# A change to a kernel

A Trainium2 kernel in raw Bass. Each change is traced through the code before it is run; then its result is given, and at the end why.

## The inputs

From the reference program:

~~~python
D_MODEL = 1024
BATCH = 1
SEQ = 256
DEPTH = 2
D_MLSTM = D_MODEL
N_MLSTM_HEADS = 4
MLSTM_HEAD_DIM = D_MLSTM // N_MLSTM_HEADS
D_CONV = D_MODEL
N_CONV_GROUPS = 8
D_MIX = D_MLSTM + D_CONV
D_IN_PROJ = 2 * D_MLSTM + 2 * D_CONV
MLSTM_CONV_K = 4
CONFORMER_CONV_K = 31
CHUNK = 128
D_FF = 4 * D_MODEL
N_ADA = 6
EPS = 1e-6
DEPTH_2 = 1
MEM_LEN = 256
RMS_EPS = 1e-6
NEG_INF = -1e30
FORCE = 1e6
POOL_WINDOWS = (2, 4, 8, 16)
POOL_GROUPS = len(POOL_WINDOWS)
POOL_GROUP_DIM = D_MODEL // 8
POOL_WIDTH = POOL_GROUPS * POOL_GROUP_DIM
NSA_HEADS = 16
NSA_KV_HEADS = 4
NSA_GROUP = NSA_HEADS // NSA_KV_HEADS
HEAD_DIM = 64
NSA_WIDTH = NSA_HEADS * HEAD_DIM
KV_WIDTH = NSA_KV_HEADS * HEAD_DIM
CMP_LEN = 32
CMP_STRIDE = 16
SEL_BLOCK = 64
N_SELECT = 16
WINDOW = 512
NSA_Q_BLOCK = 64
X_HEADS = 4
X_HEAD_DIM = 128
X_WIDTH = X_HEADS * X_HEAD_DIM
N_BUCKETS = 32
MAX_DISTANCE = 128
PEER_HEADS = 8
N_KEYS = 128
N_EXPERTS = N_KEYS * N_KEYS
PEER_QDIM = 256
PEER_HALF = PEER_QDIM // 2
def setup_inputs(seed=0):
    out = dict(first_inputs(seed))
    for name, value in second_inputs(seed + 1).items():
        if name != "x":
            out[name + "_2"] = value
    return out
def setup_inputs(seed=0):
    import zlib
    import numpy as np
    out = dict(_drawn_inputs(seed))
    spreads = {}
    factors = {'b_conv_m': 5.224,
     'g_mh': 3.716,
     'b_dw': 3.966,
     'g_cn': 2.967,
     'b_cn': 8.0,
     'pe_k_2': 64.0,
     'g_mem_2': 8.0,
     'g_ffn_2': 5.874,
     'rel_bias_2': 3.061,
     'pool_scale_2': 3.895}
    for name, (base, spread) in spreads.items():
        noise = np.random.default_rng([zlib.crc32(name.encode()), seed]).standard_normal(out[name].shape)
        drawn = base * np.exp(spread * noise) if base else spread * noise
        out[name] = __import__('jax').numpy.asarray(drawn.astype(out[name].dtype))
    for name, factor in factors.items():
        out[name] = (out[name] * factor).astype(out[name].dtype)
    return out
~~~

## The kernel

This version passes the check below. Parts that the changes do not touch are left out, as marked.

~~~python
from contextlib import ExitStack
import concourse.bass as bass
import numpy as np
from concourse import mybir
ALU = mybir.AluOpType
ACT = mybir.ActivationFunctionType
AX = mybir.AxisListType
F32 = mybir.dt.float32
U32 = mybir.dt.uint32
P = 128
T = 256
D = 1024
CT = D // P
# ... lines 14 to 16 left out
FF = 4 * D
# ... lines 18 to 21 left out
SLOT = 2048
# ... lines 23 to 30 left out
B_CONV_M, G_MH, B_DW, G_CN, B_CN = 80, 88, 96, 104, 112
# ... lines 32 to 36 left out
NCMP = (T - CMP_LEN) // CMP_STRIDE + 1
# ... lines 38 to 40 left out
PH, TOPK = 8, 16
# ... lines 42 to 45 left out
SLOTS = 2 * PH * TOPK
SINGLES = SLOTS - 8
GROUPS = [(m, BATCH) for m in range(0, SINGLES, BATCH)] + [(m, 1) for m in range(SINGLES, SLOTS)]
WEIGHED = {n: [] for n in range(SLOTS)}
# ... lines 50 to 52 left out
QUERY_AT = {h: 2 * TOPK * (h - AHEAD) + (8 if h > AHEAD else 20) if h >= AHEAD else 0 for h in range(1, PH)}
SCORES_AT = {h: QUERY_AT[h] + (10 if h >= AHEAD else 6) for h in range(1, PH)}
RETRIEVED = {u: [TOPK * (u - AHEAD) + k for k in (3, 7, 11)] for u in range(4, 2 * PH)} | {1: [4, 5, 6], 2: [13, 15, 17], 3: [22, 26, 30]}
# ... lines 56 to 83 left out
def job_columns(a, name, l, j):
# ... lines 85 to 90 left out
    if name in ("q0", "q1", "q2", "q3"):
        starts = [512 + 256 * int(name[1]) + HD * (r + 2 * hf) for r in range(2) for hf in range(2)]
# ... lines 93 to 112 left out
def lay_out(a):
# ... lines 114 to 117 left out
    ada = np.concatenate([a["w_ada"][l].T for l in range(DEPTH)]).reshape(DEPTH * ADA_TILES, P, D)
    out["ada_first"] = ada[:ADA_FIRST].reshape(2, PAIRS, P, D).transpose(1, 2, 0, 3)
    out["ada_rest"] = ada[ADA_FIRST:].reshape(-1, 2, P, D).transpose(0, 2, 1, 3)
# ... lines 121 to 132 left out
        for lo in (0, HD):
# ... lines 134 to 160 left out
def build_program(nc, a, out):
    ctx = ExitStack()
    with ctx:
# ... lines 164 to 181 left out
        ada_in = cut(2048 * ADA_BUFS).rearrange("p (b m d) -> p b m d", b=ADA_BUFS, d=D)
# ... lines 183 to 211 left out
        h_tok = piece(8192, 2048).rearrange("p (s d) -> p s d", s=2)
# ... lines 213 to 216 left out
        uv = [piece(lo, 2 * D) for lo in (4096, 6144, 14336, 16384, 18432, 22528, 12288, 20480, 24576, 10240, 26624)]
# ... lines 218 to 222 left out
        row_square = tmp[:, 2:4, :].rearrange("p c t -> p (c t)")
        aside = sb("aside", [P, SLOT + D])
        memT = aside[:, 0:SLOT].rearrange("p (c t) -> p c t", t=T)
        kxT = aside[:, SLOT:SLOT + D].rearrange("p (c t) -> p c t", t=T)
        g_fin = aside[:, SLOT:SLOT + D]
# ... lines 228 to 232 left out
        def small_piece(lo, n, rows=P):
# ... lines 234 to 260 left out
        ada_first = region[:, 0:16384].rearrange("p (j m d) -> p j m d", j=PAIRS, d=D)
# ... lines 262 to 284 left out
        mstat = sb("mstat", [P, 2, 2])
        warm = sb("warm", [P, 1])
        top_v = small_piece(0, 64).rearrange("p (c k) -> p c k", k=TOPK)
        top_i = small_piece(64, 64).bitcast(U32).rearrange("p (c k) -> p c k", k=TOPK)
        top_f = small_piece(128, 64).rearrange("p (c k) -> p c k", k=TOPK)
        best = small_piece(192, 32).rearrange("p (c k) -> p c k", k=TOPK)
        pos = small_piece(224, 32).bitcast(U32).rearrange("p (c k) -> p c k", k=TOPK)
# ... lines 292 to 296 left out
        gate = small_piece(704, 256).rearrange("p (u k) -> p u k", k=TOPK)
        gsum = sb("gsum", [P, 2 * PH])
        v_mean = gsum[:, 8:16]
        dots = small_piece(960, 256).rearrange("p (u k) -> p u k", k=TOPK)
        wgt = small_piece(1216, 256).rearrange("p (u k) -> p u k", k=TOPK)
        query_late = [aside[:, 0:SLOT], first[:, 0:SLOT], small_piece(1536, SLOT)]
        iota16 = sb("iota16", [P, TOPK])
        bias_dram = nc.dram_tensor("bias_dram", (P, NH, 512), F32, kind="Internal").ap()
        pj = [ctx.enter_context(nc.psum_tensor(f"pj{i}", [P, 2, T], F32)) for i in range(2)]
        st = ctx.enter_context(nc.psum_tensor("st", [P, CT, T], F32))
        ms = [ctx.enter_context(nc.psum_tensor(f"ms{i}", [P, 2, T], F32)) for i in range(2)]
        sems = {}
        def sem(name):
            if name not in sems:
                sems[name] = ctx.enter_context(nc.semaphore(name))
            return sems[name]
# ... lines 313 to 330 left out
                elif name[:7] == "nsa_out":
                    MERGE_BANKS.append(banks % 2)
                    banks += 1
                else:
                    banks += 2 if name == "mix" else 1
                if k == 0:
                    banks += 1 if g == "x" else 2 * (s + 1)
            banks += 1
        MERGE_BANKS += [(banks + k) % 2 for k in range(4)]
        block = ctx.enter_context(nc.Block())
        @block.sync
        def _(sp):
            sp.dma_start(c_act, a["c"].partition_broadcast(P)).then_inc(sem("c_in"), 16)
            n = 0
            for what in EARLY:
                if what == "x":
                    sp.dma_start(xT[:, :, :], a["x_cols"]).then_inc(sem("x_in"), 16)
                elif what == "cols":
                    sp.dma_start(pc[:, :, :], a["cols"]).then_inc(sem("params_in"), 16)
                elif what == "ring":
                    sp.dma_start(ring[:, n, :], a["ring_w"][n]).then_inc(ring_full[n], 16)
                    n += 1
                else:
                    j = int(what[3:])
                    sp.dma_start(ada_first[:, j], a["ada_first"][j]).then_inc(sem(f"ada_first{j}"), 16)
            sp.wait_ge(sem("ada_used"), ADA_FIRST - 2)
            sp.dma_start(memtok, a["mem_2"][0].rearrange("(s p) d -> p s d", p=P)).then_inc(sem("mem_in"), 16)
            sp.dma_start(pc2[:, :], a["cols2"]).then_inc(sem("params2_in"), 16)
            sp.dma_start(pe_T[:, :, :], a["pe_cols"]).then_inc(sem("params2_in"), 16)
            def load_layer(l):
                if l:
                    sp.wait_ge(sem("head_done"), H * l)
                sp.dma_start(wqkv[:, :, :, :], a["wqkv"][l]).then_inc(sem("wqkv_in"), 16)
                sp.dma_start(wg[:, :, :], a["wg"][l]).then_inc(sem("wg_in"), 16)
                sp.wait_ge(sem("x_spread"), 2 * l + 1)
                sp.dma_start(wvT, a["wvT"][l].rearrange("p (c d) -> p c d", d=DH)).then_inc(sem("wg_in"), 16)
                sp.dma_start(bg[0:2 * H, :], a["b_gates"][l].rearrange("(g o) -> g o", o=1)).then_inc(sem("wg_in"), 16)
            for n, (name, l, j) in enumerate(jobs):
                if n >= RING:
                    sp.wait_ge(sem("slot_used"), n - RING + 1)
                    sp.dma_start(ring[:, n % RING, :], a["ring_w"][n]).then_inc(ring_full[n % RING], 16)
                if name == "w_in" and j == 3:
                    load_layer(l)
                elif name == "gm0":
                    sp.dma_start(query_late[0], a["query_late"][0]).then_inc(sem("late_in"), 16)
                elif name == "gm2":
                    sp.wait_ge(sem("x_ready"), 2 * DEPTH * CT)
                    sp.dma_start(query_late[1], a["query_late"][1]).then_inc(sem("late_in"), 16)
                elif name == "x_out1":
                    sp.wait_ge(sem("scores_kept"), 2 * G)
                    sp.wait_ge(sem("mix_kept"), 1)
                    sp.dma_start(query_late[2], a["query_late"][2]).then_inc(sem("late_in"), 16)
            sp.wait_ge(sem("scores_kept"), len(UNITS))
# ... lines 384 to 390 stand in the diff
        def _(pool):
            nc.gpsimd.memset(ident[:, :], 0.0).then_inc(sem("pool_c"), 1)
            nc.gpsimd.memset(causal[:, :, :], 0.0).then_inc(sem("pool_c"), 1)
            nc.gpsimd.memset(pick[:, :, :], 0.0).then_inc(sem("pool_c"), 1)
            nc.gpsimd.memset(to_row[:, :, :], 0.0)
            nc.gpsimd.memset(bg[:, :], 0.0)
            nc.gpsimd.memset(ones[:, :], 1.0)
            nc.gpsimd.memset(vwide[:, :], 0.0)
            nc.gpsimd.memset(eps_col[:, :], EPS)
            nc.gpsimd.memset(tiny_col[:, :], 1e-36)
            nc.gpsimd.memset(rows_at[:, :], 0.0)
            nc.gpsimd.memset(zrow[:, :], 0.0).then_inc(sem("pool_c"), 1)
            pool.wait_ge(sem("pool_c"), 4)
            nc.gpsimd.affine_select(out=ident[:, :], in_=ident[:, :], compare_op=ALU.not_equal, fill=1.0, base=0,
                                    pattern=[[-1, P]], channel_multiplier=1)
            nc.gpsimd.affine_select(out=causal[:, :, :], in_=causal[:, :, :], compare_op=ALU.is_ge, fill=NEG, base=0,
                                    pattern=[[-P, 2], [1, T]], channel_multiplier=-1)
            nc.gpsimd.affine_select(out=to_row[:, 0:CT - 1, :], in_=to_row[:, 0:CT - 1, :], compare_op=ALU.not_equal, fill=1.0, base=0,
                                    pattern=[[1, CT - 1], [-1, CT]], channel_multiplier=0)
            nc.gpsimd.affine_select(out=rows_at.rearrange("p (q c) -> p q c", q=2), in_=rows_at.rearrange("p (q c) -> p q c", q=2),
                                    compare_op=ALU.not_equal, fill=1.0, base=0, pattern=[[-1, 2], [-2, 32]], channel_multiplier=1)
            for n, at in enumerate((0, 40, 80, 120)):
                pool.wait_ge(sem("pool_c"), 4 + n)
                nc.gpsimd.affine_select(out=fold[:, :], in_=fold[:, :], compare_op=ALU.not_equal, fill=1.0, base=-at,
                                        pattern=[[-1, 2 * H]], channel_multiplier=1).then_inc(sem("pool_c"), 1)
            for n in range(4):
                i = nc.gpsimd.affine_select(out=pick[:, :, :], in_=pick[:, :, :], compare_op=ALU.not_equal, fill=1.0, base=-32 * n,
                                            pattern=[[-1, H], [0, P]], channel_multiplier=1)
                if n < 3:
                    i.then_inc(sem("pool_c"), 1)
                    pool.wait_ge(sem("pool_c"), 9 + n)
            i.then_inc(sem("consts"), 1)
            nc.gpsimd.memset(has[:, :], 1.0).then_inc(sem("pool_c"), 1)
            pool.wait_ge(sem("pool_c"), 12)
            nc.gpsimd.affine_select(out=has[:, :], in_=has[:, :], compare_op=ALU.is_ge, fill=0.0, base=-(CMP_LEN - 1),
                                    pattern=[[0, 1]], channel_multiplier=1)
            nc.gpsimd.iota(iota16[:, :], pattern=[[1, TOPK]], base=0, channel_multiplier=0,
                           allow_small_or_imprecise_dtypes=True).then_inc(sem("pool_c"), 1)
            pool.wait_ge(sem(f"ada_first{PAIRS - 1}"), 16)
            for n in range((DEPTH * ADA_TILES - ADA_FIRST) // 2):
                if n >= ADA_BUFS:
                    pool.wait_ge(sem("ada_used"), ADA_FIRST + 2 * (n - ADA_BUFS + 1))
                pool.dma_start(ada_in[:, n % ADA_BUFS], a["ada_rest"][n]).then_inc(sem(f"ada_full{n % ADA_BUFS}"), 16)
            pool.wait_ge(sem("head_done"), H * DEPTH)
            pool.dma_start(onehot[0:N_BUCKETS, :], a["onehot"]).then_inc(sem("bias_in"), 16)
            pool.dma_start(rel[0:N_BUCKETS, :], a["rel_bias_2"]).then_inc(sem("bias_in"), 16)
            pool.wait_ge(sem("mix_ready"), DEPTH * CT)
            pool.dma_start(wgn[:, :, :], a["wgn"]).then_inc(sem("wgn_in"), 16)
            pool.dma_start(wcmp[0], a["wcmp"][0]).then_inc(sem("wcmp_in"), 16)
            pool.wait_ge(sem("bias_rows"), 2)
            pool.dma_start(bias_dram.rearrange("p h u -> h p u"), bias_w[0:NH, :].unsqueeze(1).broadcast_to([NH, P, 512])).then_inc(sem("bias_out"), 16)
            pool.wait_ge(sem("bias_out"), 16)
            for s in range(2):
                n = P * (s + 1)
# ... lines 445 to 460 left out
            for n in range(2 * PH * TOPK):
                if n == 0 or n == 8:
                    pool.wait_ge(sem("ids_ready"), n // 8 + 1)
                elif n % TOPK == 0:
                    pool.wait_ge(sem("ids_ready"), n // TOPK + 2)
# ... lines 466 to 471 left out
                if n >= NBUF:
                    pool.wait_ge(sem("v_used"), n - NBUF + 1)
                if n >= SLOTS - 2:
# ... lines 475 to 480 left out
            for hf in range(2):
                for n in range(SLOTS - 2, SLOTS):
                    pool.wait_ge(sem("v_used"), n - NBUF + (3 if hf else 1))
                    i = 2 * hf + n % 2
                    nc.gpsimd.indirect_dma_start(
                        out=uv[n % NBUF][:, D * hf:D * hf + D], out_offset=None, in_=halves,
                        in_offset=bass.IndirectOffsetOnAxis(ap=half_ids[:, i:i + 1], axis=0)).then_inc(sem(f"uv_row{n % NBUF + 2 * hf}"), 16)
        @block.tensor
        def _(pe):
# ... lines 490 to 840 left out
            for m in range(2):
# ... lines 842 to 846 left out
                if m == 0:
                    pe.wait_ge(sem("cmp_kept"), 1)
                    for n in range(2):
                        lo, hi = 32 * n, 32 * n + 2 * NCMP
                        t = nc.tensor.transpose(ms[1 - n][:, 0, lo:hi], cmp_rows[lo:hi, :], ident[lo:hi, lo:hi])
# ... lines 852 to 884 left out
            acc = st.rearrange("p c t -> p (c t)").rearrange("p (s d) -> p s d", s=2)
            def turn_residual(s):
                pe.wait_ge(sem("scores_kept"), 8 + 2 * (1 - s))
                for c in range(CT):
                    i = nc.tensor.matmul(acc[:, s, P * c:P * c + P], xT[:, c, P * s:P * s + P], ident[:, :], start=(c % 4 == 0), stop=False)
# ... lines 890 to 906 left out
            def values(u):
# ... lines 908 to 919 left out
                halves = [b[HD * hf:HD * hf + HD, 0, :].rearrange("p (a t) -> p a t", a=2) for hf in range(2)]
                for m in range(2):
                    for j in range(s + 1):
                        for hf, o in enumerate(halves):
                            nc.tensor.matmul(o, v2[:, m, j, HD * g:HD * g + HD], probsT[:, m, j, hf:R:2, :], start=(m == 0 and j == 0), stop=False)
                for hf, o in enumerate(halves):
                    i = nc.tensor.matmul(o, vc[0:nb, gp, lo:lo + HD], pcmpT[0:nb, hf:R:2, :], start=False, stop=True)
# ... lines 927 to 962 left out
            def mix_out(s, count):
                nonlocal mixed_out
                for n in range(mixed_out, mixed_out + count):
# ... lines 966 to 968 left out
                    i = nc.tensor.matmul(acc[:, s, 256 * j:256 * j + 256], merged[:, k, P * s:P * s + P], w_o[j][:, k, :], start=False, stop=(j % 2 == 1 and k == CT - 1))
# ... lines 970 to 972 left out
            def open_sums(s):
                pe.wait_ge(sem("tok_ready"), 3 * s + 2)
                pe.wait_ge(sem("x_tok_kept"), s + 1)
                for hf in range(2):
                    i = nc.tensor.matmul(acc[:, s, 512 * hf:512 * hf + 512], ident[:, :], x_tok[:, s, 512 * hf:512 * hf + 512], start=True, stop=False)
                i.then_inc(sem("sums_open"), 1)
            def to_channels(s):
                for hf in range(2):
                    pe.wait_ge(sem("tok_ready"), 3 * s + hf + 1)
                    b = take_bank().rearrange("p a t -> p (a t)")
                    for c in range(4):
                        i = nc.tensor.transpose(b[:, P * c:P * c + P], h_tok[:, s, 512 * hf + P * c:512 * hf + P * c + P], ident[:, :])
                    i.then_inc(sem("tok_turned"), 1)
                    if s == 0 and hf == 0:
# ... lines 987 to 1035 left out
            for m in range(2 * PH * TOPK):
                u, k = divmod(m, TOPK)
# ... lines 1038 to 1043 left out
                if m >= SLOTS - 2:
                    pe.wait_ge(sem(f"uv_row{m % NBUF + 2}"), 16 * (m // NBUF + 1))
                for hf in range(2):
                    i = nc.tensor.matmul(acc[:, u % 2, 512 * hf:512 * hf + 512], diag[:, m % NDIAG, :], uv[m % NBUF][:, D + 512 * hf:D + 512 * hf + 512],
                                         start=False, stop=(u >= 2 * PH - 2 and k == TOPK - 1))
                    if m == SLOTS - 1 and hf == 0:
                        i.then_inc(sem("v_used"), 1)
                i.then_inc(sem("v_used"), 1)
        @block.scalar
        def _(act):
            steps = 0
            def link(i):
                nonlocal steps
                steps += 1
                i.then_inc(sem("act_step"), 1)
                act.wait_ge(sem("act_step"), steps)
# ... lines 1060 to 1063 left out
            def std_x():
# ... lines 1065 to 1067 left out
                nc.scalar.activation(x_inv, x_pos, ACT.Sqrt, bias=eps_col[:, 0:1], scale=1.0 / D).then_inc(sem("x_std"), 1)
            def norm_pair(n):
                act.wait_ge(sem("sums_kept"), n + 1)
                nc.scalar.activation(y_inv, y_sum, ACT.Sqrt, bias=eps_col[:, 0:1], scale=1.0 / D).then_inc(sem("y_std"), 1)
                act.wait_ge(sem("y_inv_ready"), n + 1)
                for s in range(2):
                    i = nc.scalar.activation(y_diag[:, P * s:P * s + P], ident[:, :], ACT.Copy, scale=y_inv[:, s:s + 1])
# ... lines 1075 to 1079 left out
            for c in range(CT):
                nc.scalar.activation(tmp[:, c, :], xT[:, c, :], ACT.Square).then_inc(sem("x_squared"), 1)
# ... lines 1082 to 1106 left out
            def drain_y(l, which, c, job, other=None):
# ... lines 1108 to 1111 left out
                nc.scalar.activation(y[:, c, :], src, ACT.Copy, scale=mod_scale[:, l, which, c:c + 1]).then_inc(sem("y_kept"), 1)
                if c > 1:
                    act.wait_ge(sem("y_summed"), CT * n + c)
                nc.scalar.activation(y_sq if c else y_acc, src, ACT.Square).then_inc(sem("proj_drained"), 1)
                bank += 1
                act.wait_ge(sem("y_kept"), CT * n + c + 1)
                nc.scalar.activation(yg_sq if c else yg_acc, y[:, c, :], ACT.Square).then_inc(sem("y_squared"), 1)
            def drain_u(l, js, other=None):
                for j in js:
                    drain(U[:, 2 * j:2 * j + 2, :], ACT.Sigmoid if j >= 12 or 4 <= j < 8 else ACT.Copy, job=("w_in", l, j), other=other)
# ... lines 1122 to 1126 left out
            for l in range(DEPTH):
# ... lines 1128 to 1133 left out
                else:
                    drain_u(l, W_IN_ORDER[:4])
                    act.wait_ge(sem("mem_in"), 16)
                    for t in range(2):
                        link(nc.scalar.activation(mem_square, memtok[:, t, :], ACT.Square, accum_out=mstat[:, 0, t:t + 1]))
                    nc.scalar.activation(mstat[:, 1, :], mstat[:, 0, :], ACT.Sqrt, bias=eps_col[:, 0:1], scale=1.0 / D).then_inc(sem("mem_std"), 1)
                    drain_u(l, W_IN_ORDER[4:8])
                    act.wait_ge(sem("mem_scaled"), 1)
                    for t in range(2):
                        i = nc.scalar.activation(memtok[:, t, :], memtok[:, t, :], ACT.Copy, scale=mstat[:, 1, t:t + 1])
# ... lines 1144 to 1147 left out
                    for m in range(CT):
                        i = nc.scalar.activation(memT[:, m, :], st[:, m, :], ACT.Copy, scale=pc2[:, G_MEM2 + m:G_MEM2 + m + 1])
                    i.then_inc(sem("memT_ready"), 1)
                for hp in range(2):
                    for s in range(2):
                        qkv += 1
                        act.wait_ge(sem("qkv_made"), qkv)
                        for h in (2 * hp, 2 * hp + 1):
                            i = nc.scalar.activation(vtok[:, s, DH * h:DH * h + DH], pj[bank % 2][:, h % 2, :], ACT.Identity, accum_out=v_mean[:, H * s + h:H * s + h + 1])
# ... lines 1157 to 1160 left out
                link(nc.scalar.activation(v_mean, v_mean, ACT.Copy, scale=-1.0 / DH))
# ... lines 1162 to 1164 left out
                for h in range(H):
# ... lines 1166 to 1171 left out
                    if h:
                        drain(qT[:, 2 * h - 2:2 * h, :], ACT.Copy)
                drain(qT[:, 6:8, :], ACT.Copy)
                for h in range(H):
                    drain(kT[:, 2 * h:2 * h + 2, :], ACT.Copy)
# ... lines 1177 to 1180 left out
                link(nc.scalar.activation(fgr[:, 0, :], ms[0][0:H, 1, :], ACT.Copy))
                link(nc.scalar.activation(fgr[:, 1, :], fgr[:, 0, :], ACT.Abs))
                link(nc.scalar.activation(fgr[:, 1, :], fgr[:, 1, :], ACT.Exp, scale=-1.0))
# ... lines 1184 to 1192 left out
                nc.scalar.activation(en_rows, st[0:64, 5, :], ACT.Exp, scale=-1.0)
                for h in range(H):
# ... lines 1195 to 1199 left out
                    nc.scalar.activation(qT[:, 2 * h:2 * h + 2, :], st[:, 6:8, :], ACT.Square).then_inc(sem("hm_squared"), 1)
# ... lines 1201 to 1204 left out
                nc.scalar.activation(vrow, st[0:64, 2, :], ACT.Sqrt, bias=tiny_col[0:64, 0:1], scale=1.0 / DH).then_inc(sem("var_std"), 1)
                keep_mem("memv0" if l else "memk0", l, ms[1][:, 0, :]).then_inc(sem("mem_kept"), 1)
                for b in range(4):
                    act.wait_ge(sem("gn_centred"), 4 * l + b + 1)
                    nc.scalar.activation(tmp[:, 2 * b:2 * b + 2, :], U[:, 16 + 2 * b:18 + 2 * b, :], ACT.Square).then_inc(sem("gn_squared"), 1)
                act.wait_ge(sem("var_made"), 2 * l + 2)
                nc.scalar.activation(vwide[:, :], ms[0][:, 0, :], ACT.Sqrt, bias=eps_col[:, 0:1], scale=1.0 / P).then_inc(sem("var_std"), 1)
                for c in range(CT):
                    if c % 2 == 0:
                        act.wait_ge(sem("gn_scaled"), 4 * l + c // 2 + 1)
                    nc.scalar.activation(U[:, 16 + c, :], U[:, 16 + c, :], ACT.Silu, bias=pc[:, l, B_CN + c:B_CN + c + 1],
                                         scale=pc[:, l, G_CN + c:G_CN + c + 1]).then_inc(sem("mix_ready"), 1)
# ... lines 1217 to 1223 left out
                for j in range(16):
# ... lines 1225 to 1227 left out
                    nc.scalar.activation(link_dst, link_dst, ACT.Square).then_inc(sem("proj_drained"), 1)
# ... lines 1229 to 1236 left out
            def drain2(dst, name, func=ACT.Copy, shape=None):
# ... lines 1238 to 1247 left out
            def keep_keys(m, name):
                nonlocal bank
                act.wait_ge(sem("slot_used"), job_at[(name, 2, 0)] + 1)
                for hf in range(2):
                    lo = HD * hf
                    i = nc.scalar.copy(k2T[m][lo:lo + HD, hf:G:2, :], pj[bank_of()][lo:lo + HD, :, :])
# ... lines 1254 to 1260 left out
            act.sem_inc(sem("cmpT_kept"), 1)
# ... lines 1262 to 1274 left out
            for hf in range(2):
                lo = HD * hf
                nc.scalar.copy(cmpk[lo:lo + HD, hf:G:2, :], ms[1][lo:lo + HD, 0, 0:2 * NCMP].rearrange("p (g c) -> p g c", g=2))
# ... lines 1278 to 1286 left out
            def keep_fill(name):
# ... lines 1288 to 1291 left out
                elif name == "mix":
                    for m in range(2):
                        act.wait_ge(sem("mixed"), m + 1)
                        for k in range(2):
                            c = 2 * m + k
                            i = nc.scalar.activation(poolT[:, c, :], pj[bank_of()][:, k, :], ACT.Copy, scale=pc2[:, POOL_SC2 + c:POOL_SC2 + c + 1])
# ... lines 1298 to 1300 left out
                    act.sem_inc(sem("mix_kept"), 1)
# ... lines 1302 to 1305 left out
                else:
                    j = int(name[4:])
                    drain2(poolT[:, 2 * j:2 * j + 2, :], name)
                    if j == 1:
                        act.wait_ge(sem("proj_drained"), bank)
                        act.sem_inc(sem("pool_kept"), 1)
            def exponentials(u):
# ... lines 1313 to 1316 left out
                if g == "x":
                    for h in range(XH):
                        i = nc.scalar.activation(pb[:, 0, h, :], pb[:, 0, h, :], ACT.Exp, bias=sv[:, 0, 1, h:h + 1], accum_out=sv[:, 1, 1, h:h + 1])
                else:
                    nb = NCMP if s else NCMP // 2
                    for r in range(R):
                        nc.scalar.activation(pcmp[:, u % 2, r, 0:nb], pcmp[:, u % 2, r, 0:nb], ACT.Exp, bias=sv[:, 0, 0, r:r + 1], accum_out=sv[:, 1, 0, r:r + 1])
                        for m in range(2):
                            i = nc.scalar.activation(pb[:, m, r, 0:n], pb[:, m, r, 0:n], ACT.Exp, bias=sv[:, 0, 1 + m, r:r + 1], accum_out=sv[:, 1, 1 + m, r:r + 1])
                i.then_inc(sem("exp_done"), 1)
            exponentials(0)
            for u, (g, s) in enumerate(UNITS):
# ... lines 1329 to 1347 left out
                act.sem_inc(sem("turned_kept"), 1)
# ... lines 1349 to 1361 left out
                act.sem_inc(sem("o_kept"), 1)
            merged_banks += 4
            nc.scalar.activation(warm[:, :], eps_col[:, :], ACT.Sqrt)
            acc = st.rearrange("p c t -> p (c t)").rearrange("p (s d) -> p s d", s=2)
            def keep_query(j):
# ... lines 1367 to 1370 left out
                act.sem_inc(sem("proj_drained"), 1)
# ... lines 1372 to 1375 left out
            def gate_exp(u):
                act.wait_ge(sem("best_ready"), u + 1)
                if u < 2:
                    act.wait_ge(sem("tok_ready"), 3 * u + 3)
                nc.scalar.activation(gate[:, u, :], gate[:, u, :], ACT.Exp, scale=row_inv[:, u % 2:u % 2 + 1], accum_out=gsum[:, u:u + 1])
            def weigh(g):
                first, size = GROUPS[g]
                u, k = divmod(first, TOPK)
                act.wait_ge(sem("u_used"), first + size)
                nc.scalar.activation(wgt[:, u, k:k + size], dots[:, u, k:k + size], ACT.Gelu, scale=row_inv[:, u % 2:u % 2 + 1]).then_inc(sem("gelu_done"), 1)
            def diagonals(g):
                first, size = GROUPS[g]
                act.wait_ge(sem("wgt_ready"), g + 1)
                for m in range(first, first + size):
                    u, k = divmod(m, TOPK)
                    if m >= NDIAG:
                        act.wait_ge(sem("v_used"), m - NDIAG + 1)
                    nc.scalar.activation(diag[:, m % NDIAG, :], ident[:, :], ACT.Copy, scale=wgt[:, u, k:k + 1]).then_inc(sem("diag_ready"), 1)
            for s in range(2):
                act.wait_ge(sem("acc_made"), s + 1)
                link(nc.scalar.activation(row_square, acc[:, s, 512:D], ACT.Square, accum_out=mstat[:, 1, s:s + 1]))
                act.sem_inc(sem("row_std"), 1)
                for hf in range(2):
                    act.wait_ge(sem("tok_turned"), 2 * s + hf + 1)
                    nc.scalar.copy(hT[:, 4 * hf:4 * hf + 4, P * s:P * s + P], pj[bank_of()][:, :, :].rearrange("p a t -> p (a t)").rearrange("p (c t) -> p c t", t=P)).then_inc(sem("hp_ready"), 1)
                    act.wait_ge(sem("hp_ready"), 2 * s + hf + 1)
                    act.sem_inc(sem("proj_drained"), 1)
                    bank += 1
                act.wait_ge(sem("tok_ready"), 3 * s + 2)
                link(nc.scalar.activation(row_square, acc[:, s, 0:512], ACT.Square, accum_out=mstat[:, 0, s:s + 1]))
                link(nc.scalar.activation(mstat[:, 1, s:s + 1], mstat[:, 1, s:s + 1], ACT.Identity, bias=eps_col[:, 0:1], scale=1.0 / D))
                nc.scalar.activation(mstat[:, 1, s:s + 1], mstat[:, 0, s:s + 1], ACT.Sqrt, bias=mstat[:, 1, s:s + 1], scale=1.0 / D).then_inc(sem("row_std"), 1)
                if s:
                    gate_exp(0)
                act.wait_ge(sem("x_turned"), 2)
                nc.scalar.copy(x_tok[:, s, :], acc[:, s, :]).then_inc(sem("x_tok_kept"), 1)
                if s:
                    weigh(0)
                act.wait_ge(sem("query0_made"), s + 1)
                nc.scalar.copy(qpT[:, 0:2, P * s:P * s + P], pj[bank_of()][:, :, 0:P]).then_inc(sem("qp_kept"), 1)
                act.wait_ge(sem("qp_kept"), s + 1)
                act.sem_inc(sem("proj_drained"), 1)
                bank += 1
            act.wait_ge(sem("sub_scores"), 2)
            nc.scalar.copy(s_sb[:, 0, 2:4, :], ms[0][:, 1, :].rearrange("p (q t) -> p q t", q=2)).then_inc(sem("sub_scores_kept"), 1)
            def final_std(s):
                act.wait_ge(sem("v_used"), (2 * PH - 1 + s) * TOPK)
                link(nc.scalar.activation(h_tok[:, s, :], acc[:, s, :], ACT.Square, accum_out=mstat[:, 0, s:s + 1]))
                nc.scalar.activation(mstat[:, 1, s:s + 1], mstat[:, 0, s:s + 1], ACT.Sqrt, bias=eps_col[:, 0:1], scale=1.0 / D).then_inc(sem("row_std"), 1)
            for u in range(2 * PH):
                if u:
                    gate_exp(u)
                for g, (first, size) in enumerate(GROUPS):
                    if first // TOPK != u:
                        continue
                    if g:
                        weigh(g)
                    diagonals(g)
                    for head in range(1, PH):
                        if first + size == QUERY_AT[head] + 6:
                            keep_query(head)
                        elif first + size == (SCORES_AT[head] + 2) // 2 * 2:
                            keep_scores(head)
                    if u == 2 * PH - 1 and (first + size) % TOPK == 6:
                        final_std(0)
# ... lines 1441 to 1451 stand in the diff
            invs = 0
            def count(i):
                nonlocal steps
                steps += 1
                i.then_inc(sem("dve_step"), 1)
                return steps
            def link(i):
                dve.wait_ge(sem("dve_step"), count(i))
            def link_to(i, name, value):
                i.then_inc(sem(name), 1)
                dve.wait_ge(sem(name), value)
            def keep_x_sum():
                nonlocal invs
                invs += 1
                link_to(nc.vector.tensor_scalar(x_pos, x_sum, 0.0, None, ALU.max), "x_sum_kept", invs)
            def invert_x():
                dve.wait_ge(sem("x_std"), invs)
                link(nc.vector.reciprocal(x_inv, x_inv))
                for s in range(2):
                    i = nc.vector.tensor_scalar(x_diag[:, P * s:P * s + P], ident[:, :], x_inv[:, s:s + 1], None, ALU.mult)
                i.then_inc(sem("x_diag_ready"), 1)
            def over_channels(t):
                return t.unsqueeze(1).broadcast_to([P, CT, T])
            def col(l, at, c):
                return pc[:, l, at + c:at + c + 1]
            def pre_norm(l, which, c):
                if c == 0:
                    dve.wait_ge(sem("x_spread"), 2 * l + which + 1)
                nc.vector.scalar_tensor_tensor(hT[:, c, :], xT[:, c, :], mod_scale[:, l, which, c:c + 1], ms[1][:, 0, :],
                                               ALU.mult, ALU.mult).then_inc(sem("h_scaled"), 1)
            def gain_norm_mix(c):
                if c == 0:
                    dve.wait_ge(sem("x_spread"), 2 * DEPTH + 1)
                nc.vector.scalar_tensor_tensor(hT[:, c, :], xT[:, c, :], pc2[:, G_MIX2 + c:G_MIX2 + c + 1], ms[1][:, 0, :],
                                               ALU.mult, ALU.mult).then_inc(sem("h_ready"), 1)
            def sum_pair(n, between=None):
                for c in range(CT):
                    dve.wait_ge(sem("y_kept"), CT * n + c + 1)
                    if c:
                        dve.wait_ge(sem("y_summed"), CT * n + c)
                    i = nc.vector.tensor_tensor(xy if c else xy_acc, xT[:, c, :], y[:, c, :], ALU.mult)
                    if 0 < c < CT - 1:
                        made = count(i)
                        dve.wait_ge(sem("y_squared"), CT * n + c + 1)
                        nc.vector.tensor_tensor(y_acc, y_acc, y_sq, ALU.add)
                        nc.vector.tensor_tensor(yg_acc, yg_acc, yg_sq, ALU.add)
                        dve.wait_ge(sem("dve_step"), made)
                        i = nc.vector.tensor_tensor(xy_acc, xy_acc, xy, ALU.add)
                    i.then_inc(sem("y_summed"), 1)
                    if between:
                        between(c)
            def norm_pair(n, then):
                dve.wait_ge(sem("sums_made"), n + 1)
                link(nc.vector.tensor_copy(sums[:, 2:8], ms[0][:, 0, 0:6]))
                link_to(nc.vector.tensor_tensor(sums[:, 2:8], sums[:, 2:8], ms[0][:, 0, 6:12], ALU.add), "sums_kept", n + 1)
                dve.wait_ge(sem("y_std"), n + 1)
                link_to(nc.vector.reciprocal(y_inv, y_inv), "y_inv_ready", n + 1)
# ... lines 1509 to 1574 left out
            def invert_mem():
                dve.wait_ge(sem("mem_std"), 1)
                nc.vector.reciprocal(mstat[:, 1, :], mstat[:, 1, :]).then_inc(sem("mem_scaled"), 1)
            def modulation(l, first, last_col, kinds):
# ... lines 1579 to 1584 left out
                dve.sem_inc(sem("mod_kept"), 1)
# ... lines 1586 to 1603 left out
            dve.sem_inc(sem("mod_kept"), 1)
            dve.wait_ge(sem("pool_c"), 13)
            for l in range(DEPTH):
# ... lines 1607 to 1646 left out
                nc.vector.reciprocal(vrow, vrow).then_inc(sem("var_inverse"), 1)
# ... lines 1648 to 1666 left out
                nc.vector.reciprocal(vwide[:, :], vwide[:, :]).then_inc(sem("var_inverse"), 1)
# ... lines 1668 to 1688 left out
            for m in range(2):
                for g in range(2):
                    for hf in range(2):
                        src = cmpT[:, m, g, 16 * hf:16 * hf + 16 * NCMP].rearrange("p (c i) -> p c i", i=16)
                        i = nc.vector.tensor_tensor(blk[:, m, g, :, 16 * hf:16 * hf + 16], src,
                                                    pe_T[:, m, 16 * hf:16 * hf + 16].unsqueeze(1).broadcast_to([P, NCMP, 16]), ALU.add)
            i.then_inc(sem("blk_ready"), 1)
            def both_halves(k):
                for hf in range(2):
                    lo, other = HD * hf, HD * (1 - hf)
                    i = nc.vector.tensor_copy(k[other:other + HD, hf:G:2, :], k[lo:lo + HD, hf:G:2, :])
# ... lines 1700 to 1722 left out
            def scaled_scores(u):
# ... lines 1724 to 1729 left out
                if g == "x":
                    link(nc.vector.tensor_scalar(pb[:, 0], st[:, 0:R, :], float(P) ** -0.5, None, ALU.mult))
                    dve.sem_inc(sem("scores_kept"), 1)
# ... lines 1733 to 1742 left out
                dve.sem_inc(sem("scores_kept"), 1)
# ... lines 1744 to 1748 left out
            def probabilities(u):
# ... lines 1750 to 1753 left out
                if g == "x":
                    link(nc.vector.reciprocal(sv[:, 2, 1, :], sv[:, 1, 1, :]))
# ... lines 1756 to 1758 left out
                link(nc.vector.reciprocal(sv[:, 2], sv[:, 1]))
# ... lines 1760 to 1804 left out
            acc = st.rearrange("p c t -> p (c t)").rearrange("p (s d) -> p s d", s=2)
            dve.wait_ge(sem("g_ffn_in"), 16)
            def norm_tokens(s):
                dve.wait_ge(sem("acc_made"), s + 1)
                for hf in range(2):
                    if hf:
                        dve.wait_ge(sem("row_std"), 2 * s + 1)
                    lo = 512 * hf
                    nc.vector.tensor_tensor(h_tok[:, s, lo:lo + 512], acc[:, s, lo:lo + 512], g_ffn[:, lo:lo + 512], ALU.mult).then_inc(sem("tok_ready"), 1)
            def invert_row(s):
                dve.wait_ge(sem("row_std"), 2 * s + 2)
                nc.vector.reciprocal(row_inv[:, s:s + 1], mstat[:, 1, s:s + 1]).then_inc(sem("tok_ready"), 1)
# ... lines 1817 to 1827 left out
            def ids_of(u, at, n, wide=TOPK):
                h, t = divmod(u, 2)
                tf = top_f[:, 2 * t:2 * t + 2, 0:wide]
                lo, hi = TOPK * t + at, TOPK * t + at + n
                nc.vector.tensor_single_scalar(half[:, 0, lo:hi], pos[:, t, at:at + n], 4 if wide == TOPK else 3, ALU.logical_shift_right)
                link(nc.vector.tensor_single_scalar(half[:, 1, lo:hi], pos[:, t, at:at + n], wide - 1, ALU.bitwise_and))
                link(nc.vector.tensor_copy(half_f[:, :, lo:hi], half[:, :, lo:hi]))
                e = eq[:, 512 * t:512 * t + 2 * wide * n].rearrange("p (q k j) -> p q k j", q=2, j=wide)
                for q in range(2):
                    i = nc.vector.tensor_tensor(e[:, q], half_f[:, q, lo:hi].unsqueeze(2).broadcast_to([P, n, wide]),
                                                iota16[:, 0:wide].unsqueeze(1).broadcast_to([P, n, wide]), ALU.is_equal)
                link(i)
                link(nc.vector.tensor_tensor(e, e, tf.unsqueeze(2).broadcast_to([P, 2, n, wide]), ALU.mult))
                link(nc.vector.tensor_reduce(part[:, :, lo:hi], e, AX.X, ALU.add))
                nc.vector.scalar_tensor_tensor(ids[:, TOPK * u + at:TOPK * u + at + n], part[:, 0, lo:hi], float(P), part[:, 1, lo:hi],
                                               ALU.mult, ALU.add).then_inc(sem("ids_ready"), 1)
            def retrieve_ids(u):
                h, t = divmod(u, 2)
                nc.vector.tensor_copy(top_f[:, 2 * t:2 * t + 2], top_i[:, 2 * t:2 * t + 2])
                ids_of(u, 0, TOPK)
                if u == 2 * PH - 1:
                    dve.wait_ge(sem("ids_ready"), 2 * PH + 1)
                    link(nc.vector.tensor_scalar(half_ids[:, 0:2], ids[:, SLOTS - 2:SLOTS], 2.0, None, ALU.mult))
                    nc.vector.tensor_scalar(half_ids[:, 2:4], half_ids[:, 0:2], 1.0, None, ALU.add).then_inc(sem("ids_ready"), 1)
            def pair_sums(u):
                t = u % 2
                tv = top_v[:, 2 * t:2 * t + 2]
                link(nc.vector.tensor_tensor(cand[:, t, :].rearrange("p (i j) -> p i j", i=TOPK), tv[:, 0, :].unsqueeze(2).broadcast_to([P, TOPK, TOPK]),
                                             tv[:, 1, :].unsqueeze(1).broadcast_to([P, TOPK, TOPK]), ALU.add))
            def gate_of(u):
                t = u % 2
                link(nc.vector.tensor_scalar(gate[:, u, :], best[:, t, :], best[:, t, 0:1], None, ALU.subtract))
                dve.sem_inc(sem("best_ready"), 1)
            norm_tokens(0)
            dve.wait_ge(sem("sub_scores"), 1)
            scores0 = ms[0][:, 0, :].rearrange("p (q t) -> p q t", q=2)
            for c in range(2):
                i = nc.vector.max(top_v[:, c, 0:8], scores0[:, c, :])
            link(i)
            for c in range(2):
                nc.vector.max_index(top_i[:, c, 0:8], top_v[:, c, 0:8], scores0[:, c, :])
            grid = cand[:, 0, 0:64]
            link(nc.vector.tensor_tensor(grid.rearrange("p (i j) -> p i j", i=8), top_v[:, 0, 0:8].unsqueeze(2).broadcast_to([P, 8, 8]),
                                         top_v[:, 1, 0:8].unsqueeze(1).broadcast_to([P, 8, 8]), ALU.add))
            nc.vector.tensor_copy(top_f[:, 0:2, 0:8], top_i[:, 0:2, 0:8])
            link(nc.vector.max(best[:, 0, 0:8], grid))
            link(nc.vector.max_index(pos[:, 0, 0:8], best[:, 0, 0:8], grid))
            ids_of(0, 0, 8, 8)
            for c in range(2):
                i = nc.vector.match_replace(s_sb[:, 0, c, :], top_v[:, c, 0:8], scores0[:, c, :], -3.0e38)
            link_to(i, "sub_scores_kept", 1)
            for c in range(2):
                i = nc.vector.max(top_v[:, c, 8:16], s_sb[:, 0, c, :])
            link(i)
            for c in range(2):
                i = nc.vector.max_index(top_i[:, c, 8:16], top_v[:, c, 8:16], s_sb[:, 0, c, :])
            link(i)
            nc.vector.tensor_copy(top_f[:, 0:2, 8:16], top_i[:, 0:2, 8:16])
            pair_sums(0)
            link(nc.vector.match_replace(cand[:, 0, :], best[:, 0, 0:8], cand[:, 0, :], -3.0e38))
            link(nc.vector.max(best[:, 0, 8:16], cand[:, 0, :]))
            link(nc.vector.max_index(pos[:, 0, 8:16], best[:, 0, 8:16], cand[:, 0, :]))
            gate_of(0)
# ... lines 1891 to 1901 stand in the diff
                for coming in range(1, 2 * PH):
                    tops, pairs, numbers = RETRIEVED[coming]
                    if n == tops:
                        retrieve_tops(coming)
                    elif n == pairs:
                        retrieve_pairs(coming)
                    elif n == numbers:
                        retrieve_ids(coming)
                u, k = divmod(n, TOPK)
                dve.wait_ge(sem(f"uv_row{n % NBUF}"), 16 * (n // NBUF + 1))
                row = uv[n % NBUF][:, 0:D]
                nc.vector.tensor_tensor_reduce(row, row, h_tok[:, u % 2, :], 1.0, 0.0, ALU.mult, ALU.add, dots[:, u, k:k + 1]).then_inc(sem("u_used"), 1)
                for g, first, size in WEIGHED[n]:
                    u, k = divmod(first, TOPK)
                    dve.wait_ge(sem("gelu_done"), g + 1)
                    if k == 0:
# ... lines 1918 to 1927 stand in the diff
    from concourse.bass_utils import run_bass_kernel_spmd as _run
    nc = _bacc.Bacc("TRN2", target_bir_lowering=False, num_devices=1, dynamic_dma_scratch_size=4096)
    arrays, aps = {}, {}
    dist = _np.arange(256)
    large = 16 + (_np.log(_np.maximum(dist, 1) / 16.0) / _np.log(128 / 16.0) * 16).astype(_np.int64)
    bucket = _np.where(dist < 16, dist, _np.minimum(large, N_BUCKETS - 1))
    onehot = _np.zeros((N_BUCKETS, 512), _np.float32)
    onehot[bucket, 255 - dist] = 1.0
    t = _np.arange(T)
    rcount = _np.stack([1.0 / _np.minimum(t + 1, w) for w in POOL_WINDOWS]).astype(_np.float32)
    laid = lay_out({name: _np.asarray(v) for name, v in inputs.items()})
    for name, v in list(laid.items()) + [("onehot", onehot), ("rcount", rcount)]:
        v = _np.ascontiguousarray(v)
        arrays[f"in_{name}"] = v
        aps[name] = nc.dram_tensor(f"in_{name}", v.shape, mybir.dt.from_np(v.dtype), kind="ExternalInput").ap()
    out = nc.dram_tensor("out_0", (1, T, D), F32, kind="ExternalOutput").ap()
    build_program(nc, aps, out)
    r = _run(nc, [arrays], core_ids=[0])
    return r.results[0]["out_0"]
~~~

## The check

Each version is built for the chip and then run in the instruction-level simulator with its race detector on. The run must end, and the outputs must be finite and agree with the reference within bounds. A version can fail by a data race, a semaphore race, a deadlock, NaN or inf, wrong values, a read of memory that it has not written, or a refusal by the build. The simulator fills memory that was never written with NaN and refuses most reads of bytes that still belong to an earlier tile.

## Change 1, to the kernel above

~~~diff
--- before.py
+++ after.py
@@ -384,7 +384,10 @@
             sp.dma_start(g_fin, a["g_final_2"].partition_broadcast(P)).then_inc(sem("late_in"), 16)
             sp.wait_ge(sem("u_used"), SLOTS)
             for n, (s, lo, hi) in enumerate(((0, 0, D), (1, 0, 512), (1, 512, D))):
-                sp.wait_ge(sem("out_ready"), n + 1)
+                if n == 1:
+                    sp.wait_ge(sem("last_ready"), 1)
+                else:
+                    sp.wait_ge(sem("out_ready"), n // 2 + 1)
                 sp.dma_start(out[0, P * s:P * s + P, lo:hi], h_tok[:, s, lo:hi]).then_inc(sem("out_done"), 16)
             sp.wait_ge(sem("out_done"), 48)
         @block.gpsimd
@@ -1441,11 +1444,14 @@
             nc.scalar.activation(gsum[:, 0:1], eps_col[:, :], ACT.Sqrt)
             act.wait_ge(sem("out_ready"), 1)
             act.wait_ge(sem("v_used"), SLOTS)
-            link(nc.scalar.activation(h_tok[:, 1, 0:512], acc[:, 1, 0:512], ACT.Square, accum_out=mstat[:, 0, 0:1]))
+            link(nc.scalar.activation(row_square, acc[:, 1, 0:512], ACT.Square, accum_out=mstat[:, 0, 0:1]))
+            act.sem_inc(sem("row_std"), 1)
             link(nc.scalar.activation(mstat[:, 1, 0:1], mstat[:, 0, 0:1], ACT.Identity, bias=eps_col[:, 0:1], scale=1.0 / D))
             act.wait_ge(sem("v_used"), SLOTS + 1)
-            link(nc.scalar.activation(h_tok[:, 1, 512:D], acc[:, 1, 512:D], ACT.Square, accum_out=mstat[:, 0, 1:2]))
+            link(nc.scalar.activation(row_square, acc[:, 1, 512:D], ACT.Square, accum_out=mstat[:, 0, 1:2]))
             nc.scalar.activation(mstat[:, 1, 1:2], mstat[:, 0, 1:2], ACT.Sqrt, bias=mstat[:, 1, 0:1], scale=1.0 / D).then_inc(sem("row_std"), 1)
+            act.wait_ge(sem("tok_ready"), 7)
+            nc.scalar.activation(h_tok[:, 1, 0:512], h_tok[:, 1, 0:512], ACT.Copy, scale=mstat[:, 1, 1:2]).then_inc(sem("last_ready"), 1)
         @block.vector
         def _(dve):
             steps = 0
@@ -1891,11 +1897,16 @@
             ids_of(0, 8, 8)
             invert_row(0)
             norm_tokens(1)
-            def final_norm(s):
-                dve.wait_ge(sem("row_std"), s + 5)
-                link(nc.vector.reciprocal(mstat[:, 1, s:s + 1], mstat[:, 1, s:s + 1]))
-                for lo, hi in ((0, D),) if s == 0 else ((0, 512), (512, D)):
-                    nc.vector.scalar_tensor_tensor(h_tok[:, s, lo:hi], acc[:, s, lo:hi], mstat[:, 1, s:s + 1], g_fin[:, lo:hi], ALU.mult, ALU.mult).then_inc(sem("out_ready"), 1)
+            def final_norm_early():
+                dve.wait_ge(sem("row_std"), 5)
+                link(nc.vector.reciprocal(mstat[:, 1, 0:1], mstat[:, 1, 0:1]))
+                nc.vector.scalar_tensor_tensor(h_tok[:, 0, :], acc[:, 0, :], mstat[:, 1, 0:1], g_fin, ALU.mult, ALU.mult).then_inc(sem("out_ready"), 1)
+            def final_norm_late():
+                dve.wait_ge(sem("row_std"), 6)
+                link(nc.vector.tensor_tensor(h_tok[:, 1, 0:512], acc[:, 1, 0:512], g_fin[:, 0:512], ALU.mult))
+                dve.wait_ge(sem("row_std"), 7)
+                link_to(nc.vector.reciprocal(mstat[:, 1, 1:2], mstat[:, 1, 1:2]), "tok_ready", 7)
+                nc.vector.scalar_tensor_tensor(h_tok[:, 1, 512:D], acc[:, 1, 512:D], mstat[:, 1, 1:2], g_fin[:, 512:D], ALU.mult, ALU.mult).then_inc(sem("out_ready"), 1)
             for n in range(SLOTS):
                 if n == 1:
                     invert_row(1)
@@ -1918,10 +1929,10 @@
                         link(nc.vector.reciprocal(gsum[:, u:u + 1], gsum[:, u:u + 1]))
                     nc.vector.scalar_tensor_tensor(wgt[:, u, k:k + size], wgt[:, u, k:k + size], gsum[:, u:u + 1], gate[:, u, k:k + size],
                                                    ALU.mult, ALU.mult).then_inc(sem("wgt_ready"), 1)
-                if n == SLOTS - TOPK + 11:
+                if n == SLOTS - TOPK + 8:
                     dve.wait_ge(sem("late_in"), 64)
-                    final_norm(0)
-            final_norm(1)
+                    final_norm_early()
+            final_norm_late()
 def kernel(**inputs):
     import numpy as _np
     import concourse.bacc as _bacc
~~~

### Trace

1. The diff, hunk by hunk.
   - Sync: the second output transfer (n=1) waits `last_ready` 1. The others wait `out_ready` n//2+1.
   - Scalar tail: both squares now write `row_square` (tmp[:, 2:4, :]) instead of `h_tok[:, 1, ...]`. An extra `row_std` increment follows the first. A wait on `tok_ready` 7 and an in-place Copy on `h_tok[:, 1, 0:512]` with scale `mstat[:, 1, 1:2]` are added, incrementing `last_ready`.
   - Vector definitions: `final_norm(s)` is split into `final_norm_early` (row_std 5) and `final_norm_late` (row_std 6 and 7, `tok_ready` 7).
   - Vector loop: the early call moves from n = SLOTS-TOPK+11 to SLOTS-TOPK+8. The late call follows the loop.

2. `row_std` counts. Each trip of `for s in range(2)` on the scalar engine gives one `act.sem_inc` and one increment on the Sqrt: 1, 2 for s=0 and 3, 4 for s=1. `final_std(0)` gives 5. The tail gives 6 by `act.sem_inc(sem("row_std"), 1)` and 7 on the last Sqrt. Before the tail, `act.wait_ge(sem("out_ready"), 1)` holds until the early norm is done, and that norm itself waited for 5. So 6 cannot arrive before 5, and each threshold has one set of increments that can meet it.

3. `tok_ready` counts. `norm_tokens(0)` gives 2, `invert_row(0)` 3, `norm_tokens(1)` 5, and `invert_row(1)` at n=1 gives 6. `link_to(nc.vector.reciprocal(...), "tok_ready", 7)` then brings 7. The older waits (3u+3, 3s+2, 3s+hf+1) stop at 6 or below. All printed increments come from the vector engine in order, so the new wait for 7 can be met only by the reciprocal.

4. `out_ready` and the output transfers. The early norm gives 1 and the late norm 2. Sync: n=0 waits 1; n=1 waits `last_ready` 1; n=2 waits 2//2+1 = 2. The scalar wait for 1 still means that rows s=0 are finished. `out_done` still reaches 48 over three transfers. Each transfer reads only bytes that its own wait covers: (1, 0, 512) by the scalar Copy, (1, 512, D) by the last vector instruction.

5. Is there a cycle in the tail? Scalar: square low, row_std 6, Identity, wait v_used 257, square high, Sqrt, row_std 7, wait tok_ready 7, Copy. Vector: wait 6, product, wait 7, reciprocal giving tok_ready 7, last product. Row 255's matmuls need its diagonal, which the scalar engine issued before the tail, and its weight, which the vector engine made inside the loop. No wait points back, so the tail drains.

6. PSUM banks. `st` is [P, 8, 256] fp32, 2048 words, four banks. `acc[:, 1, 0:512]` is its third bank and `acc[:, 1, 512:D]` its fourth. Does the low vector product collide with anyone? `v_used` 256 comes from 255 full rows plus the `m == SLOTS - 1 and hf == 0` increment, attached to the last matmul into the third bank. The scalar square reads that bank and is completed by `link` before row_std 6; only then does the vector product read it. Meanwhile PE's final matmul and the second square are in the fourth bank. The PSUM page of the Trainium skill says that different banks run clean. The vector read of the fourth bank waits for 7, which sits on the Sqrt after the linked second square. Closed.

7. `h_tok[:, 1, 0:512]`. Formerly the scalar square used it as scratch; now the vector product writes it. The last readers are the `tensor_tensor_reduce` instructions of u=15 on the vector engine. They increment `u_used`, the scalar `weigh` waits for that, and the vector engine waits for the last `gelu_done` before leaving the loop, so the reads are complete. PE's transposes of `h_tok` finished long ago (`tok_turned`). The product is linked, hence complete before the reciprocal that signals 7; the scalar Copy then reads it in place. The last vector product writes only 512:D. No overlap.

8. `mstat`. The scalar engine rewrites `mstat[:, 0, 0:1]` and `mstat[:, 1, 0:1]` after `out_ready` 1, when the early norm has finished reading the latter. The Sqrt takes `mstat[:, 1, 0:1]` as bias and `mstat[:, 0, 1:2]` as input, both linked. The vector reciprocal waits for 7, and the Copy and last product both only read its result. Arithmetic: low half is (acc*g)*inv, high half (acc*inv)*g. These agree up to rounding. Both squares sum with eps and 1/D as before.

9. `row_square`: shape [P, 512], matching both operands; the same view is already a square's output earlier. What else could hold those bytes at the tail? The base of `tmp` is left out, so an alias with a `uv` buffer or `diag` cannot be excluded from print. If it lay in a `uv` buffer: at v_used 256 the only remaining `uv` read is row 255, buffer 255 % NBUF, columns 1536 to 2048. `row_square` is words 512 to 1024 of `tmp`, so a `tmp` filling exactly that piece would not be hit. All gathers have landed, because the vector engine and, for the last two rows, PE waited for them. Where `diag` lives is not shown. The two squares are ordered by `link`.

10. The move to n = 256-16+8 = 248. Does `row_std` 5 need the vector engine to go beyond n=248? `final_std(0)` runs in u=15 after the group whose end is 6 mod 16. The condition `first + size == QUERY_AT[head] + 6` has values 14 or 26 mod 32, which suggests BATCH = 2, so the group is (244, 2), ending at 246. Before it the scalar engine runs `diagonals(g)`, waiting `wgt_ready` g+1 for that group. The vector engine gives that when `WEIGHED[n]` holds the group. The earliest n is 245; the lag is set in lines left out. With a lag of up to three trips the weight is issued at n ≤ 248, before the test, which stands after the `WEIGHED` loop. A longer lag would deadlock here while 251 would not. The printed lines do not fix it.

11. The rest of the chain to 5: v_used 240 needs rows up to 239, whose groups are weighed six trips before group (244, 2). Gathers do not need the stalled vector engine for those rows. `late_in` 64 is four transfers of 16, the last issued after `scores_kept`, well earlier. `acc[:, 0]` (first two banks) is final once row 239 is done, since u=15 writes the other half. `h_tok[:, 0]` was last read in u=14.

12. Operands. Scalar Copy with a [P, 1] scale is already used for `diag`. `tensor_tensor` takes one PSUM and one SBUF input, within the one-PSUM-input rule of the PSUM page. `g_fin` is [P, D] and both slices fit. `link_to` and `link` are defined before their use in the vector block.

13. Weighing. Every printed ordering closes. The riskiest new access is the scalar Copy over `h_tok[:, 1, 0:512]`, closed by `act.wait_ge(sem("tok_ready"), 7)` behind the linked product. Two doubts rest on unseen lines: the weighing lag against n=248, which would mean a deadlock, and the place of `tmp`. The forecast is that the version passes.

Verdict before the run: it passes the check (chance of passing: 82 in 100).

### Result

The version passed the check. It also gave the right result on a Trainium2 chip.

## Why change 1 passed

A near version failed with a data race:

~~~text
PsumBankConflict: PSUM bank conflict (core 0): Activation READ(st) and the earlier DVE READ(st) both use PSUM bank 4, partitions 0-31, and nothing orders them: the earlier instruction is DVE instruction #2395 and engine Activation is only synchronized with DVE instructions through #2394.
Prior Instruction I-12655 : DVE TensorTensor wait:S[v_used]>=256 out=[dt.float32@region_set+9216:[[32768, 128], [1, 512]]] in=[dt.float32@st_set+1024:[[2048, 128], [1, 512]], dt.float32@aside_set+2048:[[3072, 128], [1, 512]]] op=AluOpType.mult 
[cut]
~~~

From that version to this one (the hunks that bear on the fault; 2 others are left out):

~~~diff
--- before.py
+++ after.py
@@ -1446,4 +1446,5 @@
             act.wait_ge(sem("v_used"), SLOTS)
             link(nc.scalar.activation(row_square, acc[:, 1, 0:512], ACT.Square, accum_out=mstat[:, 0, 0:1]))
+            act.sem_inc(sem("row_std"), 1)
             link(nc.scalar.activation(mstat[:, 1, 0:1], mstat[:, 0, 0:1], ACT.Identity, bias=eps_col[:, 0:1], scale=1.0 / D))
             act.wait_ge(sem("v_used"), SLOTS + 1)
@@ -1902,12 +1903,9 @@
                 nc.vector.scalar_tensor_tensor(h_tok[:, 0, :], acc[:, 0, :], mstat[:, 1, 0:1], g_fin, ALU.mult, ALU.mult).then_inc(sem("out_ready"), 1)
             def final_norm_late():
-                for hf in range(2):
-                    lo = 512 * hf
-                    dve.wait_ge(sem("v_used"), SLOTS + hf)
-                    i = nc.vector.tensor_tensor(h_tok[:, 1, lo:lo + 512], acc[:, 1, lo:lo + 512], g_fin[:, lo:lo + 512], ALU.mult)
-                link(i)
                 dve.wait_ge(sem("row_std"), 6)
+                link(nc.vector.tensor_tensor(h_tok[:, 1, 0:512], acc[:, 1, 0:512], g_fin[:, 0:512], ALU.mult))
+                dve.wait_ge(sem("row_std"), 7)
                 link_to(nc.vector.reciprocal(mstat[:, 1, 1:2], mstat[:, 1, 1:2]), "tok_ready", 7)
-                nc.vector.tensor_scalar(h_tok[:, 1, 0:512], h_tok[:, 1, 0:512], mstat[:, 1, 1:2], None, ALU.mult).then_inc(sem("out_ready"), 1)
+                nc.vector.scalar_tensor_tensor(h_tok[:, 1, 512:D], acc[:, 1, 512:D], mstat[:, 1, 1:2], g_fin[:, 512:D], ALU.mult, ALU.mult).then_inc(sem("out_ready"), 1)
             for n in range(SLOTS):
                 if n == 1:
~~~

The easiest place to break was the third of `st`'s banks, `acc[:, 1, 0:512]`, which the scalar square and the vector product with `g_fin` both read. The PSUM page decides the case: ScalarE and VectorE on one bank and quadrant at once collide, read against read included.

The near version's vector engine took the product on `dve.wait_ge(sem("v_used"), SLOTS + hf)`. With hf=0 that is the `S[v_used]>=256` in the message, and its input starts at `st_set+1024`. The scalar square waits for the same `v_used` 256, so both started on PE's signal and neither waited for the other. The message names the vector instruction; the activation is likely that square, since its text is cut.

Here `link` holds the scalar queue until the square completes. Then `act.sem_inc(sem("row_std"), 1)` makes 6, and `dve.wait_ge(sem("row_std"), 6)` precedes the product. The fourth bank is kept the same way: `dve.wait_ge(sem("row_std"), 7)` follows the second linked square and the Sqrt. Count 6 cannot stand in for 5, because the scalar tail first waits for `out_ready` 1.

The trace in hindsight. The forecast was right. Step 6 decided it, with step 2's counts.

Step 10 has two slips. "has values 14 or 26 mod 32" omits the branch `else 0`, which gives 6 for any head below AHEAD (left out). "A longer lag would deadlock here while 251 would not" holds only for lags of four to six trips: 245 + 6 = 251, and beyond that both stall.

Steps 7 and 10 rest on how `WEIGHED` is filled, step 9 on the place of `tmp`; all left out. The pass settles that the lag allows n=248 and that `row_square` clobbers nothing live in this run.

To carry over. When a normalisation tail is split so that ScalarE and VectorE both read one PSUM accumulator, check that a signal from the first reader, not only the matmul's, gates the second, bank by bank, reads against reads too.
